# A change to a kernel

A Trainium2 kernel in raw Bass. Each change is traced through the code before it is run; then its result is given, and at the end why.

## The inputs

From the reference program:

~~~python
D_MODEL = 2048
BATCH = 1
SEQ = 256
DEPTH = 1
D_MIX = D_MODEL
CONV_W = D_MIX // 2
CONV_GROUPS = 16
GLA_HEADS = 4
GLA_DV = D_MIX - CONV_W
HEAD_V = GLA_DV // GLA_HEADS
GLA_DK = GLA_DV // 2
HEAD_K = GLA_DK // GLA_HEADS
GATE_RANK = 16
GATE_TAU = 16
CHUNK = 64
CONV_K = 3
D_FF = 5632
EPS = 1e-6
D_IN = 3 * CONV_W + 2 * GLA_DK + 2 * GLA_DV + GATE_RANK
POOL_WIDTH = D_MODEL // 2
POOL_WINDOWS = (2, 4, 8, 16)
POOL_GROUPS = len(POOL_WINDOWS)
POOL_GROUP_DIM = POOL_WIDTH // POOL_GROUPS
SB_HEAD_DIM = 128
SB_HEADS = (D_MODEL // 2) // SB_HEAD_DIM
SB_WIDTH = SB_HEADS * SB_HEAD_DIM
N_BRANCHES = 2
IN_WIDTH = POOL_WIDTH + 3 * SB_WIDTH + N_BRANCHES * D_MODEL
D_FF_2 = 4 * D_MODEL
Q_BLOCK = 128
N_MOD = 6
_drawn_inputs = setup_inputs
def setup_inputs(seed=0):
    out = dict(first_inputs(seed))
    for name, value in second_inputs(seed + 1).items():
        if name != "x":
            out[name + "_2"] = value
    return out
def setup_inputs(seed=0):
    import zlib
    import numpy as np
    out = dict(_drawn_inputs(seed))
    spreads = {}
    factors = {'b_mod': 3.36,
     'mix_post_w': 3.42,
     'gate_b': 8.0,
     'gla_norm_w': 7.634,
     'ffn_pre_w': 2.916,
     'ffn_post_w': 3.796,
     'norm1_w_2': 5.67,
     'q_norm_w_2': 8.0,
     'k_norm_w_2': 8.0,
     'pool_scale_2': 3.938,
     'norm2_w_2': 8.0}
    for name, (base, spread) in spreads.items():
        noise = np.random.default_rng([zlib.crc32(name.encode()), seed]).standard_normal(out[name].shape)
        drawn = base * np.exp(spread * noise) if base else spread * noise
        out[name] = __import__('jax').numpy.asarray(drawn.astype(out[name].dtype))
    for name, factor in factors.items():
        out[name] = (out[name] * factor).astype(out[name].dtype)
    return out
~~~

## The kernel

This version passes the check below. Parts that the changes do not touch are left out, as marked.

~~~python
from contextlib import ExitStack
from dataclasses import dataclass
import concourse.bass as bass
from concourse import mybir
F32 = mybir.dt.float32
F32R = mybir.dt.float32r
BF16 = mybir.dt.bfloat16
U8 = mybir.dt.uint8
ALU = mybir.AluOpType
ACT = mybir.ActivationFunctionType
EPS = 1e-6
T = 256
NRAW = 4
NUNIT = 4
# ... lines 15 to 62 left out
JOBS = [j for js in STAGES for j in js]
INDEX = {id(j): n for n, j in enumerate(JOBS)}
# ... lines 65 to 68 left out
BANK_OF, USE_OF = {}, {}
# ... lines 70 to 72 left out
        BANK_OF[_n], USE_OF[_n] = _count % NBANK, _count // NBANK
# ... lines 74 to 76 left out
LOADS, UNITS, UNITS_OF = [], [], []
# ... lines 78 to 82 left out
def loads_of(jobs):
    out = []
    for j in jobs:
        n, k, units = INDEX[id(j)], 0, []
# ... lines 87 to 114 left out
SLOTS = [ls for ls in QKV]
AT_ALR = len(SLOTS)
# ... lines 117 to 119 left out
AT_NORM1 = len(SLOTS)
SLOTS += slots_of(O_UP, L_FFN) + [[]]
AT_NORM2 = len(SLOTS)
# ... lines 123 to 126 left out
AT_NORM3 = len(SLOTS)
SLOTS += slots_of(O_FF1, L_FF2) + [[]] * DRAIN
NSLOT = len(SLOTS)
# ... lines 130 to 186 left out
SPLITS = [[] for _ in range(NSLOT)]
# ... lines 188 to 205 left out
def build(nc, A, out):
    with ExitStack() as ctx:
        def sb(name, shape, dt=F32, on=ctx):
            return on.enter_context(nc.sbuf_tensor(name, shape, dt))
        def ps(name, shape):
            return ctx.enter_context(nc.psum_tensor(name, shape, F32))
        def sem(name):
            return ctx.enter_context(nc.semaphore(name))
        V, S, PE, G, SP = nc.vector, nc.scalar, nc.tensor, nc.gpsimd, nc.sync
        X = sb("X", [128, 16, T])
        H = sb("H", [128, 16, 2 * T], F32R)
        raw = sb("raw", [128, NRAW, 2048])
        WH = sb("WH", [128, NUNIT, 1024], F32R)
        WL = sb("WL", [128, NUNIT, 1024], F32R)
        cols = sb("cols", [128, NCOLS])
        mods = sb("mods", [128, 2, 96])
        eff = sb("eff", [128, 64])
        cb = sb("cb", [128, 2048])
        mean = sb("mean", [128, 128])
        neg_low = sb("neg_low", [128, 128])
        strict = sb("strict", [128, 128])
# ... lines 227 to 234 stand in the diff
        with ExitStack() as front:
            raw2 = sb("raw2", [128, NRAW, 2048], on=front)
        with ExitStack() as mix:
            Y = sb("Y", [128, 16, 2 * T], F32R, mix)
            Q1 = sb("Q1", [128, 4, T], on=mix)
            K1 = sb("K1", [128, 4, T], on=mix)
            PF = sb("PF", [128, 2, 4, T], on=mix)
            QK = sb("QK", [128, 8, T], on=mix)
            VN = sb("VN", [128, 2, 1024], on=mix)
            D = sb("D", [128, 8, 128], on=mix)
# ... lines 245 to 254 left out
        with ExitStack() as mix2:
            M = sb("M", [128, 16, T], on=mix2)
            YAB = sb("YAB", [128, 8, 2 * T], F32R, mix2)
            gt = sb("gt", [128, 4, T], on=mix2)
# ... lines 259 to 273 left out
        zero = eps[:, 2:3].bitcast(BF16)[:, 0:1]
        pre_bias = eff[:, 48:64]
        xr = [QK[:, k, :] for k in range(8)] + [VN[:, k // 4, k % 4 * T:(k % 4 + 1) * T] for k in range(8)]
        ALR = D[0:RANK, 0:2, :].rearrange("p a n -> p (a n)")
        w2 = OFF[0:16, :, :].rearrange("p a n -> p (a n)")
        Pf, Ff = PF[:, 0, :, :], PF[:, 1, :, :]
        QS, KS = QK[:, 0:4, :], QK[:, 4:8, :]
        oT = PF[:, :, :, :].rearrange("p a h t -> p (a h) t")
        vn = VN[:, :, :].rearrange("p a n -> p (a n)")
# ... lines 283 to 289 stand in the diff
        y_out = [QK[:, j, :] for j in range(8)] + [PF[:, j // 4, j % 4, :] for j in range(8)]
        wp = AT[:, 0:2048].rearrange("p (g c e) -> p g c e", g=4, c=2)
        invc = AT[:, 2048:3072].rearrange("p (g t) -> p g t", g=4)
        mean_r, neg_low_r, neg_one_r = exact[:, 0, :], exact[:, 1, :], exact[:, 2, :]
        U2, W2 = M[:, 0:8, :], M[:, 8:16, :]
        Z2d = VN2[:, :, :].rearrange("p a (b t) -> p (a b) t", t=T)
        at4 = AT[:, :].rearrange("p (b h k) -> p b h k", b=4, h=2)
        AL, AN, AB = at4[:, 0, :, :], at4[:, 1, :, :], at4[:, 2, :, :]
        at4r = ATr[:, :].rearrange("p (b h k) -> p b h k", b=4, h=2)
# ... lines 299 to 306 stand in the diff
            table, at, *rest = LOADS[l]
            if l in L_ALR:
                w = A[table][at].rearrange("p (k c) -> p k c", k=16)[:, :, 0:RANK]
                return [(raw_of(slot)[:, 0:16 * RANK].rearrange("p (k c) -> p k c", k=16), w)]
            if l in BESIDE:
                w = A[table].rearrange("j p c -> p j c")[:, :, 256 * at:256 * at + 256]
                dst = raw_of(slot).rearrange("p (j c) -> p j c", j=8)
                if l in O_UP:
                    return [(dst[:, 0:4, :], w[:, 0:4, :]), (dst[:, 4:8, :], w[:, 44:48, :])]
                j0 = rest[0] if rest else 0
                return [(dst, w[:, j0:j0 + 8, :])]
            n = sum(len(UNITS[u]) for u in UNITS_OF[l]) * 128
            return [(raw_of(slot)[:, 0:n], A[table][at, rest[0]] if rest else A[table][at])]
        s_c, s_c2, s_cols, s_small, s_w2, s_mask, s_wp, s_store = (
            sem(x) for x in ("s_c", "s_c2", "s_cols", "s_small", "s_w2", "s_mask", "s_wp", "s_store"))
        s_x = [sem(f"s_x{i}") for i in range(4)]
        s_raw = [sem(f"s_raw{i}") for i in range(2 * NRAW)]
        s_hi, s_lo, s_unit = sem("s_hi"), sem("s_lo"), sem("s_unit")
        s_low, s_taken = sem("s_low"), [sem(f"s_taken{i}") for i in range(NBANK)]
        s_cb, s_cact, s_mod, s_eff = sem("s_cb"), sem("s_cact"), sem("s_mod"), sem("s_eff")
        s_const = sem("s_const")
# ... lines 328 to 333 stand in the diff
            sem(x) for x in ("s_gpe", "s_gact", "s_gdve", "s_gq", "s_gfp", "s_gd"))
        s_hpe, s_hact, s_hdve = sem("s_hpe"), sem("s_hact"), sem("s_hdve")
        s_exact = sem("s_exact")
        s_yc, s_yr, s_f, s_ya, s_yb, s_mg, s_f2 = (
            sem(x) for x in ("s_yc", "s_yr", "s_f", "s_ya", "s_yb", "s_mg", "s_f2"))
        s_cv, s_cvh, s_rp, s_rh = (sem(x) for x in ("s_cv", "s_cvh", "s_rp", "s_rh"))
        s_ut, s_uc, s_us, s_up, s_fh = (sem(x) for x in ("s_ut", "s_uc", "s_us", "s_up", "s_fh"))
        s_gas, s_gap, s_gbs, s_mm, s_mh = (sem(x) for x in ("s_gas", "s_gap", "s_gbs", "s_mm", "s_mh"))
        s_f2r, s_f2h, s_xf, s_y2 = (sem(x) for x in ("s_f2r", "s_f2h", "s_xf", "s_y2"))
        s_o, s_ot, s_oc, s_og, s_op, s_oh, s_fo = (
            sem(x) for x in ("s_o", "s_ot", "s_oc", "s_og", "s_op", "s_oh", "s_fo"))
        s_gh, s_f2o = sem("s_gh"), sem("s_f2o")
        s_own_act, s_own_dve = sem("s_own_act"), sem("s_own_dve")
        EFF_GATE_MIX, EFF_A1, EFF_S1, EFF_GATE_FFN, EFF_A2, EFF_S2 = 1, 2, 3, 4, 5, 6
        EFF_GATE1, EFF_A3, EFF_S3, EFF_GATE2 = 7, 8, 9, 10
# ... lines 349 to 363 left out
        def wait_taken(eng, n):
            eng.wait_ge(s_taken[BANK_OF[n]], USE_OF[n] + 1)
        def opening_of(use):
            return [u for l in (O_UP, O_PROJ, O_FF1)[use] for u in UNITS_OF[l]]
# ... lines 368 to 406 left out
        def tensor():
# ... lines 408 to 446 left out
            def run(ls, which):
                for t in range(len(UNITS[UNITS_OF[ls[0]][which]])):
                    for l in ls:
# ... lines 450 to 455 left out
                        mm = run_tile(n, kk, WH[:, u % NUNIT, c], WL[:, u % NUNIT, c])
                        if t == len(UNITS[u]) - 1:
                            mm.then_inc(s_unit, 1)
            def run_beside(l, which):
# ... lines 460 to 469 left out
                for t, (n, _) in enumerate(UNITS[u]):
                    mm = PE.matmul(acc(n), WH[:, u % NUNIT, t * 128:(t + 1) * 128], H[:, k, T:2 * T], start=False,
                                   stop=(k == 15 and t % 2 == 1))
                mm.then_inc(s_unit, 1)
            def run_v(l, which):
# ... lines 475 to 477 left out
                for half in range(2):
                    hi = H[:, k, half * 128:half * 128 + 128]
                    lo = H[:, k, T + half * 128:T + half * 128 + 128]
                    for c in range(2):
# ... lines 482 to 484 left out
                        mm = PE.matmul(PS[half][:, b], lo, WH[:, u % NUNIT, b], start=False, stop=(k == 15))
# ... lines 486 to 490 left out
            def clear(half, again):
                for c in range(2):
                    zeros(PS[half][:, c * 512:(c + 1) * 512])
                for _ in range(again):
                    zeros(PS[half][:, 512:1024], start=False)
            def start_up():
                PE.wait_ge(s_const, 2)
                PE.wait_ge(s_c, 16)
                for c, b in enumerate((PM[2][:, :], PM[3][:, :], PS[1][:, 0:512], PS[1][:, 512:1024])):
                    PE.matmul(b, mean[0:1, :], cb[0:1, c * 512:(c + 1) * 512], start=True, stop=True).then_inc(s_cb, 1)
                zeros(PM[0][:, :])
                zeros(PM[1][:, :])
                PE.wait_ge(s_cact, 1)
                zeros(PM[2][:, :])
                zeros(PM[3][:, :])
                PE.wait_ge(s_sqadd, 3)
# ... lines 507 to 527 stand in the diff
                    wait_taken(PE, N_ALR)
                    PE.wait_ge(s_at, 5)
                    for hd in range(4):
                        mm = PE.matmul(PS[0][:, hd * T:(hd + 1) * T], w2[:, hd * 128:(hd + 1) * 128], ALR, start=True,
                                       stop=True)
                    mm.then_inc(s_gpe, 1)
                elif 24 <= h <= 56 and h % 4 == 0:
                    lev = (h - 24) // 4 - 1
                    Pb = PS[(lev + 1) % 2]
# ... lines 537 to 543 left out
                    for hd in range(4):
                        if lev == 7:
                            mm = PE.matmul(Pb[:, hd * 128:(hd + 1) * 128], KS[:, hd, 0:128], QS[:, hd, 128:256],
                                           start=True, stop=True)
                            continue
                        for b in range(2):
                            t = slice(b * 128, (b + 1) * 128)
                            if lev < 0:
                                mm = PE.matmul(Pb[:, (2 * hd + b) * 128:(2 * hd + b + 1) * 128], K1[:, hd, t],
                                               Q1[:, hd, t], start=True, stop=True)
                            else:
                                mm = PE.matmul(Pb[:, (2 * hd + b) * 64:(2 * hd + b + 1) * 64], KS[:, hd, t],
                                               queries(QS[:, hd, t], lev), start=True, stop=True)
                    mm.then_inc(s_gpe, 1)
                elif h in (58, 59):
# ... lines 559 to 562 left out
                    for hh in range(2):
                        hd = 2 * half + hh
                        for e in range(2):
# ... lines 566 to 570 left out
                            mm = PE.matmul(Pb[:, c0 + 128:c0 + 256], v1, D[:, 2 * hd + 1, :], start=False, stop=True)
                    mm.then_inc(s_gpe, 1)
                elif h == 62:
# ... lines 574 to 576 left out
                    for hd in range(4):
                        mm = PE.matmul(PS[0][:, hd * T:(hd + 1) * T], mean[:, :], qv[:, hd, 0, :], start=True, stop=True)
                    mm.then_inc(s_gpe, 1)
            def heads(h):
                if h in (22, 24):
# ... lines 582 to 588 stand in the diff
                            for c in range(2):
                                c0 = (2 * gg + e) * T
                                mm = PE.matmul(PS[half][:, c0:c0 + T], wp[:, g, c, e * 128:(e + 1) * 128],
                                               W2[:, 2 * g + c, :], start=(c == 0), stop=(c == 1))
                    mm.then_inc(s_hpe, 1)
                elif h in (34, 50):
                    first = h == 34
                    PE.wait_ge(s_hdve, 8 if first else 10)
# ... lines 597 to 599 left out
                    for half in range(2):
                        for c in range(2):
# ... lines 602 to 604 left out
                            mm = PE.matmul(b, mean_r, ATr[:, t], start=False, stop=True)
                    mm.then_inc(s_hpe, 1)
                for pair, name in pair_steps(h):
                    if name == "scores":
                        if pair == 0:
                            PE.wait_ge(s_hdve, 11)
                            PE.wait_ge(s_hact, 18)
                        else:
                            PE.wait_ge(s_hdve, 11 + 6 * (pair - 1) + 2)
                        for j in range(2):
                            hd = 2 * pair + j
                            PE.matmul(ZP[:, j, 0:256], K2[:, hd, 0:128], Q2[:, hd, :], start=True, stop=True)
                            mm = PE.matmul(ZP[:, j, 256:384], K2[:, hd, 128:256], Q2[:, hd, 128:256],
                                           start=True, stop=True)
                        mm.then_inc(s_hpe, 1)
                    elif name == "later":
                        PE.wait_ge(s_hdve, 11 + 6 * pair + 4)
# ... lines 622 to 634 stand in the diff
                        for j in range(2):
                            hd = 2 * pair + j
                            v0, v1 = VN2[:, 0, hd * 128:(hd + 1) * 128], VN2[:, 1, hd * 128:(hd + 1) * 128]
                            PE.matmul(FP[:, j, 0:128], v0, AB[:, j, 0:128], start=True, stop=True)
                            PE.matmul(FP[:, j, 128:256], v0, AB[:, j, 128:256], start=True, stop=False)
                            mm = PE.matmul(FP[:, j, 128:256], v1, AB[:, j, 256:384], start=False, stop=True)
                        mm.then_inc(s_hpe, 1)
            def side(s, half):
                if AT_ALR <= s < AT_NORM1:
                    gla(2 * (s - AT_ALR + 7) + half)
                elif AT_NORM2 <= s < AT_GB:
                    heads(2 * (s - AT_NORM2 - 1) + half)
            start_up()
            for s, ls in enumerate(SLOTS):
# ... lines 649 to 669 stand in the diff
                elif s == AT_NORM3 + 12:
                    PE.wait_ge(s_gh, 2)
                    for c in range(2):
                        beat(PS[1][:, c * 512:(c + 1) * 512])
                for n in DONE[s]:
                    if USE_OF[n]:
                        PE.wait_ge(s_taken[BANK_OF[n]], USE_OF[n])
                    else:
                        PE.wait_ge(s_at, BANK_OF[n] + 1)
                if s < AT_ALR:
# ... lines 680 to 701 left out
        def scalar():
            own = [0]
            def step(ins):
                ins.then_inc(s_own_act, 1)
                own[0] += 1
                S.wait_ge(s_own_act, own[0])
            def round_unit(u):
# ... lines 709 to 712 left out
                S.copy(part(WH), w).then_inc(s_hi, 1)
            def low_half(n):
                S.wait_ge(s_unit, JOB_ENDS[n])
                if USE_OF[n]:
                    S.wait_ge(s_taken[BANK_OF[n]], USE_OF[n])
# ... lines 718 to 723 stand in the diff
                step(S.activation(dst[:, :], src, ACT.Ln, bias=eps[:, 0:1]))
                S.activation(dst[:, :], dst[:, :], ACT.Exp, scale=-0.5).then_inc(s_rstd, 1)
            def round_h(t, i):
                S.activation(H[:, i, 0:T], t, ACT.Identity, bias=eff[:, 16 + i:17 + i]).then_inc(s_hh, 1)
            def make_h(use):
                units = opening_of(use)
                for i in range(16):
                    S.wait_ge(s_td, 16 * use + i + 1)
                    round_h(tmps[:, i % 4, :], i)
                    if i + 2 < 16:
                        round_unit(units[i + 2])
            def y_squares(use, i, y, g):
                if i >= 2:
                    S.wait_ge(s_yadd, 15 * use + i - 1)
                S.activation(SQ[use][:, i % 2, 0, :], y, ACT.Square).then_inc(s_ysq, 1)
                S.activation(SQ[use][:, i % 2, 2, :], y, ACT.Square, scale=g).then_inc(s_yz, 1)
            def behind(n, lag):
# ... lines 741 to 747 left out
                elif j.kind == "conv":
                    i = j.i % 8
                    U = cv[:, 2 + i % 2, 0:T]
# ... lines 751 to 759 left out
                    elif lag == 3 and j.i < 8:
                        wait_taken(S, n)
                        S.copy(Y[:, i, 0:T], U).then_inc(s_cvh, 1)
                elif j.kind == "r":
                    if lag == 1:
# ... lines 765 to 767 left out
                        S.activation(Q1[:, j.i % 4, :], acc(n), ACT.Silu).then_inc(s_taken[BANK_OF[n]], 1)
                    if lag == (2 if j.i < 7 else 1):
                        S.wait_ge(s_rp, j.i + 1)
                        S.copy(Y[:, 8 + j.i, 0:T], oT[:, j.i, :]).then_inc(s_rh, 1)
                elif j.kind == "out" and lag == 1:
                    S.wait_ge(s_unit, JOB_ENDS[n])
                    if j.i == 0:
# ... lines 775 to 781 stand in the diff
                    i0 = j.i % 44 - 4
                    dst = (ug, uv)[j.i // 44][:, i0 % 2, :]
                    if lag == 2:
                        wait_taken(S, n)
                        if i0 >= 2:
                            S.wait_ge(s_f, i0 - 1)
                        S.activation(dst, ub[:, 2 * (j.i // 44) + i0 % 2, 2:T + 2], ACT.Copy,
                                     scale=col("ffn_conv_w", 3 * j.i + 2)).then_inc(s_ut, 1)
                    elif lag == 3 and j.i < 44:
                        S.wait_ge(s_uc, 2 * i0 + 1)
                        S.activation(dst, dst, ACT.Silu).then_inc(s_us, 1)
                    elif lag == 4 and j.i >= 44:
# ... lines 794 to 796 left out
                        S.copy(FB[j.g % 2][:, (i0 + 4) % 11, 0:T], dst).then_inc(s_fh, 1)
                elif j.kind == "down" and j.g == 3 and lag == (2 if j.i < 14 else 1):
                    wait_taken(S, n)
# ... lines 800 to 806 stand in the diff
                    g = gt[:, j.i % 4 - 1:j.i % 4 + 1, :]
                    S.activation(g, g, ACT.Sigmoid).then_inc(s_gas, 1)
                elif j.kind == "gb" and lag == 2:
                    wait_taken(S, n)
                    S.activation(gt[:, 0, :], gt[:, 0, :], ACT.Sigmoid).then_inc(s_gbs, 1)
                elif j.kind == "bup" and lag == 2:
                    S.wait_ge(s_mm, j.i + 1)
                    S.copy(MG[:, j.i, 0:T], M[:, j.i, :]).then_inc(s_mh, 1)
                elif j.kind == "wo" and lag == 1:
                    wait_taken(S, n)
# ... lines 817 to 823 stand in the diff
                    if j.g >= 2:
                        S.wait_ge(s_unit, JOB_ENDS[FF2_LAST[j.g - 2]])
                    S.copy(FC[j.g % 2][:, j.i % 16, 0:T], gr[:, j.i % 3, :]).then_inc(s_f2h, 1)
            def gla(h):
                if h == 19:
                    S.wait_ge(s_gpe, PE_GATE)
                    for hd in range(4):
                        ins = S.activation(Pf[:, hd, :], PS[0][:, hd * T:(hd + 1) * T], ACT.Identity,
                                           bias=col("gate_b", hd))
                    ins.then_inc(s_gact, 1)
                elif h == 20:
# ... lines 835 to 838 left out
                    S.activation(Ff, Ff, ACT.Ln, bias=1.0).then_inc(s_gact, 1)
# ... lines 840 to 860 left out
                elif h == 63:
                    load_ln()
                    S.wait_ge(s_gpe, PE_NORM)
                    step(S.activation(K1[:, :, :], PS[0][:, :].rearrange("p (a n) -> p a n", n=T), ACT.Ln,
                                      bias=eps[:, 0:1], scale=8.0))
                    S.activation(K1[:, :, :], K1[:, :, :], ACT.Exp, scale=-0.5).then_inc(s_gact, 1)
            def heads(h):
# ... lines 868 to 875 left out
                elif h in (31, 47):
                    first = h == 31
                    src, n0 = (Q2, N_Q2) if first else (K2, N_K2)
# ... lines 879 to 967 left out
            def side(s, half):
                if s < AT_NORM1:
                    gla(2 * (s - AT_ALR + 7) + half)
                elif AT_NORM2 <= s < AT_GB:
                    heads(2 * (s - AT_NORM2 - 1) + half)
            for i in (2, 3):
                S.dma_start(X[:, 4 * i:4 * i + 4, :], A["x"][:, 4 * i:4 * i + 4, :]).then_inc(s_x[i], 16)
            S.dma_start(cols[:, :], A["cols"]).then_inc(s_cols, 16)
            for i, sq in enumerate((Q1[:, :, :], K1[:, :, :], Pf, Ff)):
# ... lines 977 to 979 left out
            for c, b in enumerate((PM[2][:, :], PM[3][:, :], PS[1][:, 0:512], PS[1][:, 512:1024])):
                ins = S.activation(cb[:, c * 512:(c + 1) * 512], b, ACT.Silu, scale=2048.0)
            ins.then_inc(s_cact, 1)
# ... lines 983 to 990 stand in the diff
                    round_unit(UNITS_OF[l][k % 2])
                S.wait_ge(s_mod, MOD_COUNT[0, 16 + k])
                S.activation(eff[:, k:k + 1], mods[:, 0, 16 + k:17 + k], ACT.Identity, bias=pre_bias[:, k:k + 1],
                             scale=col("mix_pre_w", k))
                S.wait_ge(s_mod, MOD_COUNT[0, k])
                step(S.activation(eff[:, 16 + k:17 + k], mods[:, 0, k:k + 1], ACT.Identity, bias=col("b_mod", k)))
# ... lines 997 to 999 left out
                t, a = tmps[:, k % 4, :], eff[:, k:k + 1]
                S.activation(H[:, k, 0:T], xr[k], ACT.Identity, bias=eff[:, 16 + k:17 + k], scale=a)
                S.activation(t, xr[k], ACT.Identity, bias=eff[:, 16 + k:17 + k], scale=a).then_inc(s_hh, 1)
# ... lines 1003 to 1005 left out
            for l, parts in ((QKV[7][0], [(Q1[:, 2 * b:2 * b + 2, :], PM[b], 128.0 ** -0.5) for b in range(2)]
                              + [(K1[:, 2 * b:2 * b + 2, :], PM[2 + b], 1.0) for b in range(2)]),
                             (QKV[7][1], [(VN[:, half, :], PS[half], 1.0) for half in range(2)])):
                S.wait_ge(s_unit, UNIT_ENDS[UNITS_OF[l][1]])
                for dst, b, f in parts:
                    if l == QKV[7][1]:
                        S.copy(dst, b[:, :]).then_inc(s_at, 1)
                    else:
                        S.activation(dst, b[:, :].rearrange("p (j t) -> p j t", j=2), ACT.Copy, scale=f).then_inc(s_at, 1)
            for s in range(AT_ALR, NSLOT):
# ... lines 1016 to 1030 stand in the diff
                    S.wait_ge(s_c2, 16)
                    S.activation(cb[:, :], cb[:, :], ACT.Silu).then_inc(s_cact, 1)
                if s == AT_OUT:
                    results(s)
                for l in SPLITS[s] if s > AT_ALR else []:
                    for u in UNITS_OF[l]:
# ... lines 1037 to 1042 left out
        def vector():
            own = [0]
            def step(ins):
                ins.then_inc(s_own_dve, 1)
                own[0] += 1
                V.wait_ge(s_own_dve, own[0])
            def rest_unit(u):
                _, w, part = unit_src(u)
                V.wait_ge(s_hi, u + 1)
                V.tensor_tensor(part(WL), w, part(WH).bitcast(F32), ALU.subtract).then_inc(s_lo, 1)
# ... lines 1053 to 1059 left out
            def mod_cols(dst, which, tile, wname, plus_one, bias, j=0, n=16):
                V.wait_ge(s_mod, max(MOD_COUNT[which, tile + j + k] for k in range(n)))
                src = mods[:, which, tile + j:tile + j + n]
                ins = V.tensor_tensor(dst, src, col(bias, tile + j, n), ALU.add)
                if plus_one:
                    step(ins)
                    ins = V.tensor_scalar(dst, dst, 1.0, None, ALU.add)
                if wname:
                    step(ins)
                    ins = V.tensor_tensor(dst, dst, col(wname, j, n), ALU.mult)
                ins.then_inc(s_eff, 1)
# ... lines 1071 to 1097 left out
            def behind(n, lag):
                j = JOBS[n]
                if j.kind == "conv":
                    MP, i = cv[:, 1, :], j.i % 8
                    U = cv[:, 2 + i % 2, 0:T]
# ... lines 1103 to 1137 left out
                elif j.kind == "up":
                    b, i0 = j.i // 44, j.i % 44 - 4
                    U, dst = ub[:, 2 * b + i0 % 2, :], (ug, uv)[b][:, i0 % 2, :]
# ... lines 1141 to 1292 left out
            def heads(h):
# ... lines 1294 to 1305 left out
                elif h == 18:
# ... lines 1307 to 1311 left out
                    for g in range(4):
                        src = (W2, Z2d, W2, Z2d)[g]
                        ins = V.tensor_tensor(W2[:, 2 * g:2 * g + 2, :], src[:, 2 * g:2 * g + 2, :],
# ... lines 1315 to 1333 left out
                elif h in (36, 52):
                    first = h == 36
                    src, w = (Q2, qc[:, 0:1]) if first else (K2, col("k_norm_w_2"))
# ... lines 1337 to 1347 left out
                for pair, name in pair_steps(h):
# ... lines 1349 to 1354 left out
                    elif name == "less":
# ... lines 1356 to 1358 left out
                        for jj in range(2):
                            ins = V.scalar_tensor_tensor(out=AN[:, jj, :], in0=z[:, jj, :], scalar=0.0, in1=AL[:, jj, :],
                                                         op0=ALU.max, op1=ALU.add)
                        ins.then_inc(s_hdve, 1)
                    elif name == "plus":
                        for jj in range(2):
                            ins = V.scalar_tensor_tensor(out=AB[:, jj, :], in0=z[:, jj, :], scalar=0.0, in1=AL[:, jj, :],
                                                         op0=ALU.min, op1=ALU.subtract)
                        ins.then_inc(s_hdve, 1)
                    elif name == "strict":
                        V.wait_ge(s_hdve, 11 + 6 * pair + 1)
                        for jj in range(2):
                            nd = AN[:, jj, :].rearrange("p (b n) -> p b n", b=3)[:, 0:3:2, :]
                            ins = V.tensor_tensor(nd, nd, diag, ALU.mult)
                        ins.then_inc(s_hdve, 1)
                    elif name == "low":
                        V.wait_ge(s_hact, 18 + 5 * pair + 2)
                        V.tensor_tensor(AW, AN, AH.bitcast(F32), ALU.subtract).then_inc(s_hdve, 1)
# ... lines 1377 to 1383 stand in the diff
                            bd = AB[:, jj, :].rearrange("p (b n) -> p b n", b=3)[:, 0:3:2, :]
                            ins = V.tensor_tensor(bd, bd, diag, ALU.mult)
                        ins.then_inc(s_hdve, 1)
            def side(s, half):
                if s < AT_NORM1:
                    gla(2 * (s - AT_ALR + 7) + half)
                elif AT_NORM2 <= s < AT_GB:
                    heads(2 * (s - AT_NORM2 - 1) + half)
# ... lines 1392 to 1395 left out
            def openings(s):
                if AT_NORM1 + 9 <= s < AT_NORM1 + 9 + 4 * 8:
# ... lines 1398 to 1402 left out
                    elif at == 3:
                        V.wait_ge(s_og, p + 1)
                        V.tensor_tensor(co[:, 1, :], co[:, 1, :], co[:, 0, :], ALU.mult).then_inc(s_op, 1)
# ... lines 1406 to 1408 left out
                elif s in (AT_NORM3 + 9, AT_NORM3 + 11):
                    half = (s - AT_NORM3 - 9) // 2
                    V.wait_ge(s_gh, half + 1)
# ... lines 1412 to 1429 stand in the diff
                    if y_of and i < 16:
                        V.wait_ge(s_own_dve, at)
                        V.tensor_tensor(X[:, i, :], X[:, i, :], y_of(i), ALU.add).then_inc(s_xd, 1)
                def scaled(i):
                    if i < 16:
# ... lines 1435 to 1450 stand in the diff
                    V.wait_ge(s_hh, 16 * (use + 1) + i + 1)
                    rest_h(tmps[:, i % 4, :], i)
                    gated(i + 3)
                    if i + 2 < 16:
                        rest_unit(units[i + 2])
                    new_x(i + 3, own[0])
            V.memset(mean[:, :], 1.0 / 2048).then_inc(s_const, 1)
            V.memset(eps[:, 2:3], 0.0)
            V.memset(eps[:, 0:1], EPS).then_inc(s_const, 1)
            V.wait_ge(s_cols, 16)
            V.scalar_tensor_tensor(out=pre_bias, in0=col("b_mod", 16, 16), scalar=1.0, in1=col("mix_pre_w", 0, 16),
                                   op0=ALU.add, op1=ALU.mult).then_inc(s_pre, 1)
            V.wait_ge(s_sq, 2)
            V.tensor_tensor(Q1[:, :, :], Q1[:, :, :], K1[:, :, :], ALU.add).then_inc(s_sqadd, 1)
# ... lines 1465 to 1468 left out
            for k in range(16):
                mod(0, 16 + k)
                mod(0, k)
                if k in (0, 2, 5, 8):
                    i = (0, 2, 5, 8).index(k)
                    V.wait_ge(s_rstd, 1)
                    dst = QK[:, 4 * i:4 * i + 4, :] if i < 2 else VN[:, i - 2, :].rearrange("p (a t) -> p a t", t=T)
                    V.tensor_tensor(dst, X[:, 4 * i:4 * i + 4, :],
                                    rstd[:, :].rearrange("p (a t) -> p a t", a=1).broadcast_to([128, 4, T]),
                                    ALU.mult).then_inc(s_xr, 1)
# ... lines 1479 to 1481 left out
                rest(H[:, k, :], tmps[:, k % 4, :]).then_inc(s_h, 1)
# ... lines 1483 to 1485 left out
            for s in (AT_ALR - 1, AT_ALR):
                for l in SPLITS[s]:
                    for u in UNITS_OF[l]:
                        rest_unit(u)
            for which, tile in MODS_AT[AT_ALR - 1]:
                mod(which, tile)
# ... lines 1492 to 1518 stand in the diff
                if s != AT_OUT:
                    results(s)
                side(s, 1)
                for which, tile in MODS_AT[s]:
# ... lines 1523 to 1528 stand in the diff
                G.dma_start(dst[:, :], A["mats"][k]).then_inc(s_small, 16)
            G.wait_ge(s_mod, MOD_COUNT[0, 95])
            G.dma_start(cb[:, :], A["c_2"].broadcast_to([128, 2048])).then_inc(s_c2, 16)
            G.wait_ge(s_h, 48)
            G.dma_start(AT[:, 0:2048], A["w_pool_2"]).then_inc(s_wp, 16)
            G.dma_start(invc, A["inv_count"].broadcast_to([128, 4, T])).then_inc(s_wp, 16)
        JOB_OF = {(j.kind, j.g, j.i): n for n, j in enumerate(JOBS)}
        LOAD_OF = {u: l for l, us in enumerate(UNITS_OF) for u in us}
        LOW_COUNT = {n: c + 1 for c, n in enumerate(LOWS)}
        DOWN_LAST = [JOB_OF["down", g, 15] for g in range(4)]
        FF2_LAST = [JOB_OF["ff2", g, 15] for g in range(4)]
# ... lines 1540 to 1608 left out
~~~

## The check

Each version is built for the chip and then run in the instruction-level simulator with its race detector on. The run must end, and the outputs must be finite and agree with the reference within bounds. A version can fail by a data race, a semaphore race, a deadlock, NaN or inf, wrong values, a read of memory that it has not written, or a refusal by the build. The simulator fills memory that was never written with NaN and refuses most reads of bytes that still belong to an earlier tile.

## Change 1, to the kernel above

~~~diff
--- before.py
+++ after.py
@@ -227,8 +227,8 @@
         masks = sb("masks", [128, 8, 128], U8)
         tmps = sb("tmps", [128, 4, T])
         rstd = sb("rstd", [128, T])
-        rstd2 = sb("rstd2", [128, T])
-        SX = sb("SX", [128, T])
+        ident = sb("ident", [128, 128])
+        tok = sb("tok", [128, 16])
         eps = sb("eps", [128, 8])
         PM = [ps(f"PM{i}", [128, 512]) for i in range(NBANK)]
         PS = [ps(f"PS{i}", [128, 1024]) for i in range(2)]
@@ -283,7 +283,8 @@
         SQ = [b[:, 0:6 * T].rearrange("p (r q t) -> p r q t", r=2, q=3) for b in (vn, fb)]
         ST = [D[:, 0:6, :].rearrange("p a n -> p (a n)").rearrange("p (q t) -> p q t", q=3),
               fb[:, 6 * T:9 * T].rearrange("p (q t) -> p q t", q=3)]
-        S0, S2, S3, S23 = PS[0][:, 0:T], PS[0][:, 2 * T:3 * T], PS[0][:, 3 * T:4 * T], PS[0][:, 2 * T:4 * T]
+        S0, S0_TOK = PS[0][:, 0:T], PS[0][:, 512:514]
+        sx, ty, ry, tx, rx, u_tok = (tok[:, 2 * i:2 * i + 2] for i in range(6))
         y2 = Y2[:, :, :].rearrange("p a t -> p (a t)")
         uo = y2[:, 0:8 * (T + 2)].rearrange("p (j t) -> p j t", j=8)
         co = y2[:, 8 * (T + 2):8 * (T + 2) + 2 * T].rearrange("p (b t) -> p b t", b=2)
@@ -299,8 +300,16 @@
         AH, AW = at4r[:, 0, :, :], at4r[:, 1, :, :]
         ZP = PS[0][:, :].rearrange("p (h k) -> p h k", h=2)
         FP = PS[1][:, :].rearrange("p (h k) -> p h k", h=2)
+        F0 = PS[1][:, 0:512].rearrange("p (h k) -> p h k", h=2)
+        F1 = PS[1][:, 512:768].rearrange("p (h k) -> p h k", h=2)
         def col(name, i=0, n=1):
             return cols[:, COLS[name] + i:COLS[name] + i + n]
+        def joint_job(use, i):
+            return JOB_OF[("out", "down", "wo")[use], 3 if use == 1 else 0, 12 + i]
+        def totals(use):
+            return PM[BANK_OF[joint_job(use, 0)]][:, 0:2], PM[BANK_OF[joint_job(use, 1)]][:, 0:4]
+        def on_all_of(use, i):
+            return PM[BANK_OF[joint_job(use, i)]][:, 0:T]
         def raw_of(slot):
             return raw[:, slot, :] if slot < NRAW else raw2[:, slot - NRAW, :]
         def load_aps(l, slot):
@@ -328,6 +337,7 @@
         s_sq, s_sqadd, s_pre, s_xr, s_at = (sem(x) for x in ("s_sq", "s_sqadd", "s_pre", "s_xr", "s_at"))
         s_sqmm, s_ysq, s_yz, s_xz, s_yadd, s_ysum, s_u, s_rstd = (
             sem(x) for x in ("s_sqmm", "s_ysq", "s_yz", "s_xz", "s_yadd", "s_ysum", "s_u", "s_rstd"))
+        s_rt, s_rc, s_bc, s_ident, s_sx = (sem(x) for x in ("s_rt", "s_rc", "s_bc", "s_ident", "s_sx"))
         s_xd = sem("s_xd")
         s_td, s_hh, s_h = (sem(x) for x in ("s_td", "s_hh", "s_h"))
         s_gpe, s_gact, s_gdve, s_gq, s_gfp, s_gd = (
@@ -507,21 +517,59 @@
                 for i in range(4):
                     mm = PE.matmul(S0, mean[:, :], Q1[:, i, :], start=(i == 0), stop=(i == 3))
                 mm.then_inc(s_sqmm, 1)
+                for half in range(2):
+                    for i in range(4):
+                        mm = PE.matmul(S0_TOK[:, half:half + 1], Q1[:, i, half * 128:half * 128 + 128], mean[:, 0:1],
+                                       start=(i == 0), stop=(i == 3))
+                mm.then_inc(s_sqmm, 1)
+            def by_token(dst, terms, stop):
+                for half in range(2):
+                    mm = PE.matmul(dst[:, half:half + 1], terms[:, half * 128:half * 128 + 128], mean[:, 0:1],
+                                   start=False, stop=(stop and half == 1))
+                return mm
+            def empty(use, i):
+                wait_taken(PE, joint_job(use, i))
+                PE.matmul(PM[BANK_OF[joint_job(use, i)]][:, 0:8], zero.broadcast_to([128, 128]),
+                          zero.broadcast_to([128, 8]), start=True, stop=False)
+            def on_all(use, i, r):
+                wait_taken(PE, joint_job(use, i))
+                PE.wait_ge(s_ident, 16)
+                b = PM[BANK_OF[joint_job(use, i)]]
+                for half in range(2):
+                    mm = PE.matmul(b[:, half * 128:half * 128 + 128], r[:, half:half + 1].broadcast_to([128, 128]),
+                                   ident[:, :], start=True, stop=True)
+                mm.then_inc(s_bc, 1)
             def y_sums(use):
+                b0, b1 = totals(use)
+                empty(use, 0)
+                empty(use, 1)
                 PE.wait_ge(s_yadd, 15 * (use + 1))
-                PE.matmul(S0, mean[:, :], ST[use][:, 0, :], start=True, stop=False)
+                by_token(b0, ST[use][:, 0, :], False)
+                for q in (1, 2):
+                    by_token(b1[:, 2 * q - 2:2 * q], ST[use][:, q, :], False)
                 PE.wait_ge(s_ysq, 16 * (use + 1))
-                PE.matmul(S0, mean[:, :], SQ[use][:, 1, 0, :], start=False, stop=True).then_inc(s_ysum, 1)
-                PE.matmul(S23, mean[:, :], ST[use][:, 1:3, :].rearrange("p q t -> p (q t)"), start=True, stop=False)
+                by_token(b0, SQ[use][:, 1, 0, :], True).then_inc(s_ysum, 1)
                 PE.wait_ge(s_yz, 16 * (use + 1))
                 PE.wait_ge(s_xz, 16 * (use + 1))
-                PE.matmul(S23, mean[:, :], SQ[use][:, 1, 1:3, :].rearrange("p q t -> p (q t)"), start=False,
-                          stop=True).then_inc(s_ysum, 1)
+                by_token(b1[:, 0:2], SQ[use][:, 1, 1, :], False)
+                by_token(b1[:, 2:4], SQ[use][:, 1, 2, :], True).then_inc(s_ysum, 1)
+                PE.wait_ge(s_rc, 2 * use + 1)
+                on_all(use, 2, ry)
+                clear(1, 1)
+                PE.wait_ge(s_rc, 2 * use + 2)
+                on_all(use, 3, rx)
+                clear(0, 1)
             def x_sums():
+                b0, _ = totals(2)
+                empty(2, 0)
                 PE.wait_ge(s_yadd, 45)
-                PE.matmul(S0, mean[:, :], gt[:, 2, :], start=True, stop=False)
+                by_token(b0, gt[:, 2, :], False)
                 PE.wait_ge(s_ysq, 48)
-                PE.matmul(S0, mean[:, :], gt[:, 1, :], start=False, stop=True).then_inc(s_ysum, 1)
+                by_token(b0, gt[:, 1, :], True).then_inc(s_ysum, 1)
+                clear(1, 1)
+                PE.wait_ge(s_rc, 5)
+                on_all(2, 3, rx)
+                clear(0, 1)
             def gla(h):
                 if h == 18:
                     PE.wait_ge(s_w2, 16)
@@ -582,7 +630,6 @@
                     half = (h - 22) // 2
                     PE.wait_ge(s_hdve, 6)
                     PE.wait_ge(s_wp, 32)
-                    PE.wait_ge(s_rstd, 5)
                     for gg in range(2):
                         g = 2 * half + gg
                         for e in range(2):
@@ -622,13 +669,12 @@
                         PE.wait_ge(s_exact, 3)
                         if pair:
                             PE.wait_ge(s_yb, 2 * pair)
-                        for j in range(2):
-                            PE.matmul(FP[:, j, 0:256], neg_low_r, AH[:, j, 0:256], start=True, stop=False)
-                            PE.matmul(FP[:, j, 0:256], neg_low_r, AW[:, j, 0:256], start=False, stop=False)
-                            PE.matmul(FP[:, j, 128:256], neg_one_r, AH[:, j, 256:384], start=False, stop=False)
-                            PE.matmul(FP[:, j, 128:256], neg_one_r, AW[:, j, 256:384], start=False, stop=True)
-                            PE.matmul(FP[:, j, 256:384], neg_low_r, AH[:, j, 256:384], start=True, stop=False)
-                            mm = PE.matmul(FP[:, j, 256:384], neg_low_r, AW[:, j, 256:384], start=False, stop=True)
+                        PE.matmul(F0, neg_low_r, AH[:, :, 0:256], start=True, stop=False)
+                        PE.matmul(F0, neg_low_r, AW[:, :, 0:256], start=False, stop=False)
+                        PE.matmul(F0[:, :, 128:256], neg_one_r, AH[:, :, 256:384], start=False, stop=False)
+                        PE.matmul(F0[:, :, 128:256], neg_one_r, AW[:, :, 256:384], start=False, stop=True)
+                        PE.matmul(F1, neg_low_r, AH[:, :, 256:384], start=True, stop=False)
+                        mm = PE.matmul(F1, neg_low_r, AW[:, :, 256:384], start=False, stop=True)
                         mm.then_inc(s_hpe, 1)
                     elif name == "out":
                         PE.wait_ge(s_hdve, 11 + 6 * pair + 6)
@@ -649,21 +695,12 @@
                 if s == AT_NORM1:
                     PE.wait_ge(s_gact, ACT_RSTD)
                     y_sums(0)
-                    clear(1, 8)
-                    PE.wait_ge(s_u, 1)
-                    clear(0, 8)
                 elif s == AT_NORM2:
                     PE.wait_ge(s_o, 2)
                     y_sums(1)
-                    clear(1, 8)
-                    PE.wait_ge(s_u, 2)
-                    clear(0, 8)
                 elif s == AT_NORM3:
                     PE.wait_ge(s_hdve, 11 + 6 * 3 + 2)
                     x_sums()
-                    clear(1, 8)
-                    PE.wait_ge(s_rstd, 6)
-                    clear(0, 2)
                 if s == AT_NORM1 + 9:
                     PE.wait_ge(s_o, 2)
                     beat(PS[1][:, 0:512])
@@ -718,6 +755,10 @@
                 S.copy(low(n), bank(n)[:, T:2 * T]).then_inc(s_low, 1)
             def load_ln():
                 S.preload_act_table_set("natural_log")
+            def load_root():
+                S.preload_act_table_set("sqrt_and_others")
+            def root(dst, src):
+                S.activation(dst, src, ACT.Sqrt, bias=eps[:, 0:1]).then_inc(s_rt, 1)
             def load_logs():
                 S.preload_act_table_set("natural_log_exp_and_others")
             def to_rstd(dst, src):
@@ -775,7 +816,7 @@
                         S.wait_ge(s_yr, 8)
                         S.wait_ge(s_eff, EFF_GATE_MIX)
                     elif j.i == 2:
-                        load_ln()
+                        load_root()
                     y_squares(0, j.i, acc(n), eff[:, 32 + j.i:33 + j.i])
                     S.copy(y_out[j.i], acc(n)).then_inc(s_taken[BANK_OF[n]], 1)
                 elif j.kind == "up":
@@ -800,7 +841,7 @@
                     if j.i == 0:
                         S.wait_ge(s_eff, EFF_GATE_FFN)
                     elif j.i == 2:
-                        load_ln()
+                        load_root()
                     y_squares(1, j.i, Y2[:, j.i, :], eff[:, 32 + j.i:33 + j.i])
                 elif j.kind == "ga" and lag == 2 and j.i % 2:
                     wait_taken(S, n)
@@ -817,7 +858,7 @@
                     if j.i >= 2:
                         S.wait_ge(s_yadd, 30 + j.i - 1)
                     if j.i == 4:
-                        load_ln()
+                        load_root()
                     S.activation(gt[:, j.i % 2, :], X[:, j.i, :], ACT.Square).then_inc(s_ysq, 1)
                 elif j.kind == "ff1" and lag == 2:
                     S.wait_ge(s_f2r, j.i - 7)
@@ -983,8 +1024,9 @@
             load_ln()
             S.wait_ge(s_const, 2)
             S.wait_ge(s_sqmm, 1)
-            S.copy(SX[:, :], S0)
             to_rstd(rstd, S0)
+            S.wait_ge(s_sqmm, 2)
+            S.copy(sx, S0_TOK).then_inc(s_sx, 1)
             S.wait_ge(s_pre, 1)
             for k in range(16):
                 for l in QKV[k // 2]:
@@ -1016,15 +1058,14 @@
                 if s in (AT_NORM1, AT_NORM2):
                     use = (AT_NORM1, AT_NORM2).index(s)
                     S.wait_ge(s_ysum, 2 * use + 1)
-                    to_rstd(rstd, S0)
-                    load_ln()
+                    root(ty, totals(use)[0])
                     S.wait_ge(s_u, use + 1)
-                    to_rstd(rstd2, SX[:, :])
+                    root(tx, sx)
                     S.wait_ge(s_eff, (EFF_S1, EFF_S2)[use])
                     make_h(use)
                 elif s == AT_NORM3:
                     S.wait_ge(s_ysum, 5)
-                    to_rstd(rstd2, S0)
+                    root(tx, totals(2)[0])
                     S.wait_ge(s_eff, EFF_S3)
                     make_h(2)
                 if s == AT_C2:
@@ -1377,7 +1418,8 @@
                     elif name == "add":
                         V.wait_ge(s_hpe, 6 + 3 * pair)
                         V.wait_ge(s_hdve, 11 + 6 * pair + 2)
-                        V.tensor_tensor(AB, AB, FP[:, :, 0:384], ALU.add).then_inc(s_hdve, 1)
+                        V.tensor_tensor(AB[:, :, 0:256], AB[:, :, 0:256], F0, ALU.add)
+                        V.tensor_tensor(AB[:, :, 256:384], AB[:, :, 256:384], F1, ALU.add).then_inc(s_hdve, 1)
                     elif name == "diagonal":
                         V.wait_ge(s_hact, 18 + 5 * pair + 3)
                         for jj in range(2):
@@ -1412,18 +1454,22 @@
                     f = FC[0][:, 4 * half:4 * half + 4, :]
                     V.tensor_tensor(f[:, :, T:2 * T], go[:, :, :], f[:, :, 0:T].bitcast(F32), ALU.subtract).then_inc(s_f2o, 1)
             def mean_square(use):
-                u = tmps[:, 3, :]
+                xy, yy = totals(use)[1][:, 0:2], totals(use)[1][:, 2:4]
+                V.wait_ge(s_rt, 2 * use + 1)
+                V.reciprocal(ry, ty).then_inc(s_rc, 1)
+                V.wait_ge(s_rc, 2 * use + 1)
                 V.wait_ge(s_ysum, 2 * use + 2)
-                V.wait_ge(s_rstd, 2 * use + 2)
-                step(V.tensor_tensor(u, S3, rstd[:, :], ALU.mult))
-                step(V.scalar_tensor_tensor(out=u, in0=S2, scalar=2.0, in1=u, op0=ALU.mult, op1=ALU.add))
-                step(V.tensor_tensor(u, u, rstd[:, :], ALU.mult))
-                V.tensor_tensor(SX[:, :], SX[:, :], u, ALU.add).then_inc(s_u, 1)
+                step(V.tensor_tensor(u_tok, yy, ry, ALU.mult))
+                step(V.scalar_tensor_tensor(out=u_tok, in0=xy, scalar=2.0, in1=u_tok, op0=ALU.mult, op1=ALU.add))
+                step(V.tensor_tensor(u_tok, u_tok, ry, ALU.mult))
+                V.wait_ge(s_sx, 1)
+                V.tensor_tensor(sx, sx, u_tok, ALU.add).then_inc(s_u, 1)
             def make_h(use, y_of):
                 units = opening_of(use)
                 def gated(i):
                     if y_of and i < 16:
-                        V.scalar_tensor_tensor(out=y_of(i), in0=y_of(i), scalar=eff[:, 32 + i:33 + i], in1=rstd[:, :],
+                        V.scalar_tensor_tensor(out=y_of(i), in0=y_of(i), scalar=eff[:, 32 + i:33 + i],
+                                               in1=on_all_of(use, 2),
                                                op0=ALU.mult, op1=ALU.mult).then_inc(s_own_dve, 1)
                         own[0] += 1
                 def new_x(i, at):
@@ -1435,16 +1481,23 @@
                         if y_of:
                             V.wait_ge(s_xd, 16 * use + i + 1)
                         V.scalar_tensor_tensor(out=tmps[:, i % 4, :], in0=X[:, i, :], scalar=eff[:, i:i + 1],
-                                               in1=rstd2[:, :], op0=ALU.mult, op1=ALU.mult).then_inc(s_td, 1)
-                for i in range(3):
-                    gated(i)
-                    if i:
-                        new_x(i - 1, own[0] - 1)
+                                               in1=on_all_of(use, 3),
+                                               op0=ALU.mult, op1=ALU.mult).then_inc(s_td, 1)
+                if y_of:
+                    V.wait_ge(s_bc, 2 * use + 1)
+                    gated(0)
+                V.wait_ge(s_rt, 2 * use + (2 if y_of else 1))
+                V.reciprocal(rx, tx).then_inc(s_rc, 1)
+                gated(1)
+                new_x(0, own[0] - 1)
+                V.wait_ge(s_eff, (EFF_S1, EFF_S2, EFF_S3)[use])
+                V.wait_ge(s_bc, 2 * use + (2 if y_of else 1))
+                scaled(0)
+                new_x(1, own[0])
+                gated(2)
+                scaled(1)
                 new_x(2, own[0])
-                V.wait_ge(s_eff, (EFF_S1, EFF_S2, EFF_S3)[use])
-                V.wait_ge(s_rstd, (3, 5, 6)[use])
-                scaled(0)
-                scaled(1)
+                rest_unit(units[1])
                 for i in range(16):
                     if i:
                         scaled(i + 1)
@@ -1492,27 +1545,27 @@
             for s in range(AT_ALR, NSLOT):
                 if s in (AT_NORM1, AT_NORM2):
                     use = (AT_NORM1, AT_NORM2).index(s)
-                    mod_cols(eff[:, 0:16], *((0, 64, "ffn_pre_w", True, "b_mod"), (1, 16, "norm1_w_2", True, "b_ada_2"))[use])
-                    mod_cols(eff[:, 16:32], *((0, 48, None, False, "b_mod"), (1, 0, None, False, "b_ada_2"))[use])
                     for j in range(4):
                         taken(JOB_OF[("out", "down")[use], 3 * use, 15 - j])
-                    for u in opening_of(use)[0:2]:
-                        rest_unit(u)
                     mean_square(use)
                     make_h(use, (lambda i: y_out[i]) if use == 0 else (lambda i: Y2[:, i, :]))
                     if use == 0:
                         V.memset(ub[:, :, 0:2], 0.0)
                         V.memset(uo[:, :, 0:2], 0.0).then_inc(s_const, 1)
                 elif s == AT_NORM3:
-                    mod_cols(eff[:, 0:16], 1, 64, "norm2_w_2", True, "b_ada_2")
-                    mod_cols(eff[:, 16:32], 1, 48, None, False, "b_ada_2")
                     for j in range(4):
                         taken(JOB_OF["wo", 0, 15 - j])
                     make_h(2, None)
                 if s == AT_OUT:
                     results(s)
-                for l in SPLITS[s] if s > AT_ALR and s not in (AT_NORM1 - 2, AT_NORM2 - 2) else []:
-                    for u in UNITS_OF[l]:
+                if s + 1 in (AT_NORM1, AT_NORM2, AT_NORM3):
+                    use = (AT_NORM1, AT_NORM2, AT_NORM3).index(s + 1)
+                    mod_cols(eff[:, 0:16], *((0, 64, "ffn_pre_w", True, "b_mod"), (1, 16, "norm1_w_2", True, "b_ada_2"),
+                                             (1, 64, "norm2_w_2", True, "b_ada_2"))[use])
+                    mod_cols(eff[:, 16:32], *((0, 48, None, False, "b_mod"), (1, 0, None, False, "b_ada_2"),
+                                              (1, 48, None, False, "b_ada_2"))[use])
+                for l in SPLITS[s] if s > AT_ALR else []:
+                    for u in UNITS_OF[l][0:1] if s in (AT_NORM1 - 2, AT_NORM2 - 2, AT_NORM3 - 2) else UNITS_OF[l]:
                         rest_unit(u)
                 side(s, 0)
                 openings(s)
@@ -1523,6 +1576,7 @@
                     mod(which, tile)
         def pool():
             G.wait_ge(s_h, 12)
+            G.dma_start(ident[:, :], A["mats"][0]).then_inc(s_ident, 16)
             G.dma_start(w2, A["gate_w2"]).then_inc(s_w2, 16)
             G.dma_start(D[:, :, :], A["masks"]).then_inc(s_mask, 16)
             for dst, k in ((neg_low, 1), (strict, 2)):
~~~

### Trace

1. Hunks in order.
- Allocations: `rstd2`, `SX` (1024 B each) become `ident` (512 B) and `tok` (64 B).
- Views: `S0_TOK` = PS[0] columns 512:514; six 2-column slices of `tok`; `F0`, `F1` over PS[1]; `joint_job`, `totals`, `on_all_of` over the PM banks of jobs 12..15.
- Semaphores `s_rt, s_rc, s_bc, s_ident, s_sx`.
- PE: token sums in `start_up`; `by_token`, `empty`, `on_all`; rewritten `y_sums`, `x_sums`; `s_rstd` wait removed in heads 22/24; "later" in six merged matmuls; clears moved.
- ACT: `load_root`, `root`, the copy into `sx`, and the norm slots.
- DVE: "add" in two parts; `mean_square`; `make_h` prologue; `mod_cols` one slot earlier; unit splitting.
- Pool: DMA of `ident`.

2. Space. SBUF shrinks by 1472 B per partition. The printed semaphores come to about a hundred plus five, under the 256 on the core, of which some are reserved. `tok` slices cover columns 0..11 of 16.

3. Start-up sums. For half 0, four matmuls with stationary `Q1[:, i, 0:128]` and moving `mean[:, 0:1]` accumulate in column 512; half 1 opens column 513 with start=True. Does that destroy column 512? The Trainium skill's PSUM page says the first matmul clears bits and not data, and column 512 is already complete. Meanwhile ACT reads S0 in columns 0:256, the other bank of PS[0], so no collision. ACT waits `s_sqmm` 2 before copying.

4. Can PE overwrite S0_TOK before the copy reads it? The copy precedes every ACT write of H and its `s_hh`; V waits on ACT's result before `s_h`, and the V projections into PS[0] need H. ACT's queue is strict FIFO. Whether a hidden beat touches PS[0] in between is not printed.

5. `empty(use, i)`: for use 0 it waits for `out` 12 and 13 to be taken, then a zero matmul with start=True sets columns 0:8 of each bank. `by_token` with start=False then adds: b0 gets ST q=0 and SQ q=0; b1[:, 0:2] gets q=1; b1[:, 2:4] gets q=2. The old S2 was q=1 and S3 was q=2; `xy` and `yy` match. Columns used are at most 4 of the 8 emptied, so every bit is set. b0's stop falls on half 1 only, as `run_beside` closes one bank with t odd.

6. Banks in flight. ACT reads b0 (bank of job 12) after `s_ysum` 1 while PE writes b1 (job 13's). V reads b1 after `s_ysum` 2 while PE's next write is job 14's bank. V reads that after `s_bc` 1 while PE writes job 15's bank. Four consecutive jobs over four PM banks are distinct, so the pairs never share one.

7. Counts. `s_rt`: 1,2 / 3,4 / 5. Waits: `2*use+1` gives 1,3; `2*use+2` gives 2,4; use 2 waits 5. `s_rc`: ry 1, rx 2, ry 3, rx 4, rx 5; PE waits 1,2,3,4,5. `s_bc`: 1,2,3,4,5 against waits 1,2,3,4,5. `s_ysum`: ACT waits 1,3,5, V waits 2,4. All agree.

8. Cycle check in a norm slot: PE sums, ACT `root(ty)`, V `reciprocal(ry)`, PE `on_all(2)`; V then computes `u_tok` and increments `s_u`; ACT `root(tx)`; V `gated(0)` needs only `s_bc` 1, then waits `s_rt` 2; PE waits `s_rc` 2 and increments `s_bc` 2; `scaled(0)` runs. No wait points backwards.

9. Same-engine hazards. `u_tok` uses `step` each time. `ry` is read after `s_rc`. `sx` at use 1 was written by V at use 0; V has since passed `s_rt` 2, which followed ACT's `s_u` wait. `ty` rewritten by ACT at use 1 follows V's read through `s_rc` 1, PE and `s_ysum` 3. `ry` rewritten after PE's read: V passed `s_bc` 1.

10. `make_h` prologue with own = a: gated(0) gives a+1; gated(1) a+2; `new_x(0, a+1)`; `new_x(1, a+2)`; gated(2) a+3; `new_x(2, a+3)`. `scaled(0)` and `scaled(1)` wait `s_xd` 1 and 2. At i=0 the loop skips `scaled(1)`; at i=1 it does `scaled(2)`; at i=15 `scaled(16)` is empty. For use 2 the gated parts vanish.

11. Does PE overwrite the broadcast banks while V reads them? The opening accumulates eight tiles, and both PS tensors are cleared for it. Later PM jobs come after the opening, which needs low H[15]; V writes that after `scaled(15)`, the last reader. The waits in `DONE` do not cover these reads, so this data chain does. The slot contents are not printed in full.

12. Broadcast: stationary r[token] repeated over 128 columns, moving `ident`, output [m, n] = r[n] if mats[0] is the identity. Its content is not printed; the name and the gap before mats 1 and 2 fit. The DMA is awaited with `s_ident` 16.

13. Operands: `scalar_tensor_tensor` has one PSUM tensor input in `gated`, `scaled` and `mean_square`, within the limit of one. Writes to PSUM come only from PE.

14. Removed `s_rstd` 5 in heads 22: ACT's old S0 read was already behind the old `s_u` 2. S0 is no longer written in norms. `clear(0, 1)` no longer needs `s_u` either; the last PS[0] reader at NORM1 is behind `s_gact`, and the old S0 matmul began at that same gate. Remaining printed `s_rstd` wait is for 1, still supplied.

15. "later": F0 is 2×256 = 512 columns, one bank; F1 is 512:768. `F0[:, :, 128:256]` adds AH 256:384, the same terms as before. The F1 start touches only the other bank. "add" covers 0:256 and 256:384 with FIFO order under one increment, so `s_hdve` is unchanged.

16. Units: slot NORM-2 now splits unit 0, and `make_h` splits unit 1 before `units[2]`. `s_lo` stays in order provided SPLITS[NORM-1] is empty, which the old code, splitting units 0 and 1 in the NORM slot, needed for uses 0 and 1. ACT still rounds both in NORM-2.

17. `mod_cols` one slot earlier: V waits `s_mod` for tiles up to 79. If `MODS_AT[NORM-1]` held such a tile, V would wait on its own later work. That table is not printed. The `s_eff` numbering holds if each gate comes before its A, as `y_squares` at job 0 needs for uses 0 and 1. No reader of the old eff columns is left.

18. Tables: `load_root` comes before Sqrt; the squares and copies near it are cheap functions. `sqrt(ms+eps)` then reciprocal equals the old exponent form.

19. Weighing: no printed line yields a fault. The riskiest new accesses are V's PSUM reads of the broadcast banks, closed by `s_bc` and by the H[15] dependency; the residual risk is the unseen mod schedule. The forecast is a pass.

Verdict before the run: it passes the check (chance of passing: 79 in 100).

### Result

The version passed the check.

## Why change 1 passed

A near version failed with a data race:

~~~text
PsumBankConflict: PSUM bank conflict (core 0): Activation READ(PM3) and the earlier DVE READ(PM3) both use PSUM bank 3, partitions 0-31, and nothing orders them: the earlier instruction is DVE instruction #462 and engine Activation is only synchronized with DVE instructions through #461.
[cut]
~~~

From that version to this one:

~~~diff
--- before.py
+++ after.py
@@ -228,5 +228,4 @@
         tmps = sb("tmps", [128, 4, T])
         rstd = sb("rstd", [128, T])
-        rstd2 = sb("rstd2", [128, T])
         ident = sb("ident", [128, 128])
         tok = sb("tok", [128, 16])
@@ -632,5 +631,4 @@
                     PE.wait_ge(s_hdve, 6)
                     PE.wait_ge(s_wp, 32)
-                    PE.wait_ge(s_rstd, 5)
                     for gg in range(2):
                         g = 2 * half + gg
@@ -1064,8 +1062,4 @@
                     S.wait_ge(s_u, use + 1)
                     root(tx, sx)
-                    S.wait_ge(s_bc, 2 * use + 1)
-                    S.copy(rstd[:, :], on_all_of(use, 2)).then_inc(s_rstd, 1)
-                    S.wait_ge(s_bc, 2 * use + 2)
-                    S.copy(rstd2[:, :], on_all_of(use, 3)).then_inc(s_rstd, 1)
                     S.wait_ge(s_eff, (EFF_S1, EFF_S2)[use])
                     make_h(use)
@@ -1073,6 +1067,4 @@
                     S.wait_ge(s_ysum, 5)
                     root(tx, totals(2)[0])
-                    S.wait_ge(s_bc, 5)
-                    S.copy(rstd2[:, :], on_all_of(2, 3)).then_inc(s_rstd, 1)
                     S.wait_ge(s_eff, EFF_S3)
                     make_h(2)
@@ -1478,5 +1470,5 @@
                     if y_of and i < 16:
                         V.scalar_tensor_tensor(out=y_of(i), in0=y_of(i), scalar=eff[:, 32 + i:33 + i],
-                                               in1=on_all_of(use, 2) if i < 3 else rstd[:, :],
+                                               in1=on_all_of(use, 2),
                                                op0=ALU.mult, op1=ALU.mult).then_inc(s_own_dve, 1)
                         own[0] += 1
@@ -1490,5 +1482,5 @@
                             V.wait_ge(s_xd, 16 * use + i + 1)
                         V.scalar_tensor_tensor(out=tmps[:, i % 4, :], in0=X[:, i, :], scalar=eff[:, i:i + 1],
-                                               in1=on_all_of(use, 3) if i < 2 else rstd2[:, :],
+                                               in1=on_all_of(use, 3),
                                                op0=ALU.mult, op1=ALU.mult).then_inc(s_td, 1)
                 if y_of:
@@ -1507,5 +1499,4 @@
                 new_x(2, own[0])
                 rest_unit(units[1])
-                V.wait_ge(s_rstd, (3, 5, 6)[use])
                 for i in range(16):
                     if i:
~~~

The easiest place to break is the pair of broadcast banks `on_all_of(use, 2)` and `on_all_of(use, 3)`. Here only DVE reads them: `gated` and `scaled` take them as `in1` for every `i`, after `V.wait_ge(s_bc, ...)`. ACT reads only `totals(use)[0]`, a different bank of the four, or `sx` in SBUF.

The near version added `S.copy(rstd[:, :], on_all_of(use, 2))` and two copies of `on_all_of(..., 3)` on ACT, while DVE still read the same banks for `i < 3` and `i < 2`. Both engines waited only on the same PE increment of `s_bc`, so neither waited for the other. The message says this of PM3: an Activation read, DVE instruction #462 earlier, and synchronization only through #461. It does not name the pair; likely it is one of those copies against a `gated` or `scaled` read.

The rule comes from the message and the Trainium skill's PSUM page: two engines may not access one bank and quadrant at once, reads against reads included. On a chip the near version could raise the collision error and misread (not run).

PE's reuse of the banks is held off by `H[15]`, whose low half DVE makes after `scaled(15)`.

The trace in hindsight. The forecast was right. Steps 6 and 11 decided it, on bank separation and on the last DVE read before PE's reuse. The recounts of `s_rt`, `s_rc`, `s_bc`, `s_ysum` and `own` hold.

The gap: step 6 separates ACT from PE and DVE from PE, but no step says that ACT never reads the broadcast banks beside DVE, the near version's fault.

Steps 4, 11, 12, 16 and 17 leaned on left-out lines: beats, slot contents, `mats[0]`, `SPLITS`, `MODS_AT`. Step 14 argued the `clear(0, 1)` move for the first norm only. The pass settles these for the simulator's run, including the deadlock doubt of step 17.

To carry over. When a value is broadcast into a PSUM bank for several consumers, list every engine that reads that bank: a shared wait on the producer orders none of them against each other, and two readers on different engines already conflict.
